# A change to a kernel

A Trainium2 kernel in raw Bass. Each change is traced through the code before it is run; then its result is given, and at the end why.

## The inputs

From the reference program:

~~~python
D_MODEL = 1024
BATCH = 1
SEQ = 256
DEPTH = 1
D_RNN = 1024
RNN_BLOCKS = 16
RNN_BLOCK = D_RNN // RNN_BLOCKS
CONV_W = 4
RGLRU_C = 8.0
N_HEADS = 8
HEAD_DIM = 64
V_DIM = 2 * HEAD_DIM
ATT_QK = N_HEADS * 2 * HEAD_DIM
ATT_V = N_HEADS * V_DIM
Q_BLOCK = 128
N_BRANCH = 2
D_IN = 2 * D_RNN + 2 * ATT_QK + ATT_V + N_BRANCH * D_MODEL
NUM_BUCKETS = 32
MAX_EXACT = NUM_BUCKETS // 2
MAX_DISTANCE = 128
N_EXPERTS = 32
TOP_K = 4
D_FF = D_MODEL
SWIGLU_LIMIT = 7.0
SWIGLU_ALPHA = 1.702
MOE_BLOCK = 128
EPS = 1e-6
NEG_INF = -1e30
kernel_name = 'hybrid_rglru_diffattn_moe_block'
_drawn_inputs = setup_inputs
def setup_inputs(seed: int = 0) -> dict:
    key = jax.random.key(seed)
    ks = jax.random.split(key, 32)
    L = DEPTH
    def nrm(k, shape, scale):
        return jax.random.normal(k, shape, jnp.float32) * scale
    a0 = jax.random.uniform(ks[9], (L, D_RNN), jnp.float32, 0.9, 0.999)
    return {
        'x': nrm(ks[0], (BATCH, SEQ, D_MODEL), 1.0),
        'norm_mix_g': 1.0 + nrm(ks[1], (L, D_MODEL), 0.05),
        'w_in': nrm(ks[2], (L, D_MODEL, D_IN), D_MODEL ** -0.5),
        'conv_w': nrm(ks[3], (L, CONV_W, D_RNN), CONV_W ** -0.5),
        'conv_b': nrm(ks[4], (L, D_RNN), 0.02),
        'w_rg_a': nrm(ks[5], (L, RNN_BLOCKS, RNN_BLOCK, RNN_BLOCK), RNN_BLOCK ** -0.5),
        'b_rg_a': nrm(ks[6], (L, RNN_BLOCKS, RNN_BLOCK), 0.02),
        'w_rg_x': nrm(ks[7], (L, RNN_BLOCKS, RNN_BLOCK, RNN_BLOCK), RNN_BLOCK ** -0.5),
        'b_rg_x': nrm(ks[8], (L, RNN_BLOCKS, RNN_BLOCK), 0.02),
        'lru_lambda': jnp.log(a0) - jnp.log1p(-a0),
        'diff_lambda_q1': nrm(ks[10], (L, HEAD_DIM), 0.1),
        'diff_lambda_k1': nrm(ks[11], (L, HEAD_DIM), 0.1),
        'diff_lambda_q2': nrm(ks[12], (L, HEAD_DIM), 0.1),
        'diff_lambda_k2': nrm(ks[13], (L, HEAD_DIM), 0.1),
        'subln_g': 1.0 + nrm(ks[14], (L, V_DIM), 0.05),
        'rel_bias_table': nrm(ks[15], (NUM_BUCKETS, N_HEADS), 0.3),
        'w_proj_rnn': nrm(ks[16], (L, D_RNN, D_MODEL), D_RNN ** -0.5),
        'w_proj_att': nrm(ks[17], (L, ATT_V, D_MODEL), ATT_V ** -0.5),
        'w_out': nrm(ks[18], (L, D_MODEL, D_MODEL), D_MODEL ** -0.5),
        'norm_ffn_g': 1.0 + nrm(ks[19], (L, D_MODEL), 0.05),
        'w_router': nrm(ks[20], (L, D_MODEL, N_EXPERTS), D_MODEL ** -0.5),
        'b_router': nrm(ks[21], (L, N_EXPERTS), 0.01),
        'w_gate_e': nrm(ks[22], (L, N_EXPERTS, D_MODEL, D_FF), D_MODEL ** -0.5),
        'b_gate_e': nrm(ks[23], (L, N_EXPERTS, D_FF), 0.02),
        'w_up_e': nrm(ks[24], (L, N_EXPERTS, D_MODEL, D_FF), D_MODEL ** -0.5),
        'b_up_e': nrm(ks[25], (L, N_EXPERTS, D_FF), 0.02),
        'w_down_e': nrm(ks[26], (L, N_EXPERTS, D_FF, D_MODEL), D_FF ** -0.5),
        'b_down_e': nrm(ks[27], (L, N_EXPERTS, D_MODEL), 0.02),
        'norm_final_g': 1.0 + nrm(ks[28], (D_MODEL,), 0.05),
    }
def setup_inputs(seed=0):
    import zlib
    import numpy as np
    out = dict(_drawn_inputs(seed))
    spreads = {}
    factors = {'b_rg_a': 20.541,
     'b_rg_x': 14.037,
     'diff_lambda_q1': 4.374,
     'b_gate_e': 6.717,
     'b_up_e': 8.0,
     'b_down_e': 6.354,
     'b_router': 2.73}
    for name, (base, spread) in spreads.items():
        noise = np.random.default_rng([zlib.crc32(name.encode()), seed]).standard_normal(out[name].shape)
        drawn = base * np.exp(spread * noise) if base else spread * noise
        out[name] = __import__('jax').numpy.asarray(drawn.astype(out[name].dtype))
    for name, factor in factors.items():
        out[name] = (out[name] * factor).astype(out[name].dtype)
    return out
~~~

## The kernel

This version passes the check below. Parts that the changes do not touch are left out, as marked.

~~~python
import math
from contextlib import ExitStack
import numpy as np
import concourse.bass as bass
from concourse import mybir
F32 = mybir.dt.float32
BF16 = mybir.dt.bfloat16
I32 = mybir.dt.int32
ALU = mybir.AluOpType
ACT = mybir.ActivationFunctionType
AX_X = mybir.AxisListType.X
P = 128
D = 1024
KC = D // P
T = 256
TT = T // P
# ... lines 17 to 21 left out
NE = 32
TOPK = 4
JB = 64
JOBS = 52
# ... lines 26 to 28 left out
CH = 512
NQ = 2
KQ = KC // NQ
DIFFS = 384
EPS = 1e-6
# ... lines 34 to 39 left out
GELU_B = math.sqrt(2.0 / math.pi)
V_CONVW, V_CONVB, V_BA, V_BX, V_LAM, V_SUB, V_FFN = 0, 32, 40, 48, 56, 64, 65
# ... lines 42 to 50 stand in the diff
    return max(u for u, (m, c, _) in enumerate(UNITS) if (m, c) == STREAM[i]) + 1
def bucket_onehot():
# ... lines 53 to 69 left out
identity_ready constants_ready bias_rows_cleared bias_row_terms triangle_ready job_tiles_cleared
x_squared x_ms x_std x_normed vectors_turned vectors_ready norm_turned norm_low_ready norm_high_ready
bias_vector_done bias_vector_ready lambda_sums_ready lambda_exps_ready softplus_in
softplus_exp softplus_ready conv_ready gates_done gates_out decay_ready multiplier_in
# ... lines 74 to 82 stand in the diff
sigmoid gate_ready up_done up_clamped activation activation_turned activation_out weighted_selection
scatter_turned scatter_ready half_used down_done output_half_out output_out scattered""".split()
def hybrid_block(nc, A, out):
    with ExitStack() as ctx:
# ... lines 87 to 91 left out
        WU = sb("w_up_sb", [P, KC, D])
        WD = sb("w_down_sb", [P, KC, D])
        wst = WD[:, :, :].rearrange("p a n -> p (a n)").rearrange("p (s k n) -> p s k n", s=2, k=KC)
# ... lines 95 to 103 left out
        iT = tile(5)
# ... lines 105 to 114 left out
        x2 = tile(8, TT)
        x2p = tile(10, TT)
# ... lines 117 to 120 left out
        gfrow = WU[:, 0, :]
        brow, brest = WU[:, 4:7, :], WU[:, 7, :]
        xT = tile(4)
        xgT = arena[:, 4, 0:1024].rearrange("p (k n) -> p k n", k=KC)
        avT = [tile(4, 4, 1024, 512), tile(4, 4, 1536, 512)]
        gm, sg, uc, av = (arena[:, 5, 512 * n:512 * (n + 1)] for n in range(4))
        result = tile(10, TT)
        ys = [arena[:, 11, 0:512], arena[:, 11, 512:1024]]
        scat = arena[:, 11, D:D + 512].rearrange("p (h t n) -> p h t n", h=2, t=TT)
        junk = arena[:, 11, D + CH:D + 2 * CH]
# ... lines 131 to 133 left out
        r_log, r_gt, r_eq, r_rank, r_exp = (rt(64 * n, TT, NE) for n in range(5))
        r_mask, r_gate = rt(320, TT, NE), rt(384, TT, NE)
        r_max, r_nmx, r_ngt, r_need = rt(448, TT, 8), rt(464, TT), rt(466, TT), rt(468, TT)
# ... lines 137 to 142 left out
        ident = sb("ident", [P, P])
        ones = sb("ones", [P, T])
        iota_slot = sb("iota_slot", [P, 2 * JB])
# ... lines 146 to 152 left out
        wr = sb("wr", [P, KC, NE])
        brb = sb("brb", [P, NE])
        g2T = sb("g2T", [P, NQ, KQ])
# ... lines 156 to 158 left out
        small = sb("small", [P, TT, 8])
# ... lines 160 to 166 left out
        tri = wm[:, 0:P]
        selw = wm[:, :].rearrange("p (t n) -> p t n", t=TT)
        sel = wT[:, 0:TT * P].rearrange("p (t n) -> p t n", t=TT)
        columns = lamv[:, :, :].rearrange("p a n -> p (a n)")
        jcol = columns[:, 0:TT * JOBS].rearrange("p (t n) -> p t n", t=TT)
# ... lines 172 to 175 left out
        both = [ctx.enter_context(nc.psum_tensor(f"banks{i}", [P, 2, 512], F32)) for i in (2, 4)]
        last = [ctx.enter_context(nc.psum_tensor(f"bank{i}", [P, 512], F32)) for i in (6, 7)]
        bank = edge + [two[:, n, :] for two in both for n in range(2)] + last
        def halves(ps):
# ... lines 180 to 186 stand in the diff
        chunk_loaded = [sem("chunk_loaded_0"), sem("chunk_loaded_1")]
        half_loaded = [[sem(f"ring_{n}_loaded_{q}") for q in range(NQ)] for n in range(RING)]
# ... lines 189 to 197 left out
        def _(eng):
            for t in range(TT):
                eng.dma_start(hn[:, t, :], A["x"][0, t * P:(t + 1) * P, :]).then_inc(s[f"x_loaded_{t}"], 16)
            eng.dma_start(gain[:, :], A["norm_mix_g"].rearrange("l (c p) -> (l c) p", p=P)).then_inc(s["gain_loaded"], 16)
            def chunk(i):
                m, c = STREAM[i]
# ... lines 204 to 210 stand in the diff
                              ).then_inc(chunk_loaded[i % 2], 16)
            chunk(0)
            for r, a in ((V_CONVB, A["conv_b"]), (V_LAM, A["lru_lambda"])):
# ... lines 214 to 219 left out
            eng.dma_start(pv[V_SUB:V_SUB + 1, :], A["subln_g"]).then_inc(s["vectors_loaded"], 16)
# ... lines 221 to 228 left out
            for g, name in enumerate(["w_rg_a", "w_rg_x"]):
                for half in range(2):
                    src = A[name][0].rearrange("(n b) c d -> b c n d", b=2)[half]
# ... lines 232 to 244 left out
            eng.dma_start(tb[:, :, :], shifted).then_inc(s["bias_tile_loaded"], 16)
            def expert_load(m, slot, q, expert):
# ... lines 247 to 252 stand in the diff
                    eng.wait_ge(s["bias_rows_cleared"], 1)
                    for copy in range(3):
                        rows = slice(copy * NE, (copy + 1) * NE)
                        for m, name in enumerate(["b_gate_e", "b_up_e", "b_down_e"]):
# ... lines 257 to 265 stand in the diff
                if i == STREAM.index(("patt", 1)):
                    eng.wait_ge(s["att_ready"], 4)
# ... lines 268 to 281 stand in the diff
                return bass.ds(e, 1)
            def second_down(it, i, expert):
                for q in range(NQ):
                    eng.wait_ge(job["half_used"], it * (12 * BODY) + (12 * i + q + 1))
                    expert_load("w_down_e", pair_slot(i, 5), q, expert)
            def next_pair(it, i, first, second):
                for x, m, expert in ((6, "w_gate_e", first), (7, "w_up_e", first), (8, "w_gate_e", second),
                                     (9, "w_up_e", second), (10, "w_down_e", first)):
                    for q in range(NQ):
                        eng.wait_ge(job["half_used"], it * (12 * BODY) + (12 * i + 2 * (x - 5) + q + 1))
# ... lines 292 to 312 left out
        def _(eng):
# ... lines 314 to 340 left out
            eng.tensor_copy(bpart, brow).then_inc(s["bias_row_terms"], 1)
            second, third = slice(NE, 2 * NE), slice(2 * NE, 3 * NE)
            for m in range(3):
                done = 1 + 4 * m
# ... lines 345 to 350 left out
                eng.tensor_copy(bpart[third, m, :], brest[third]).then_inc(s["bias_row_terms"], 1)
# ... lines 352 to 355 left out
                eng.tensor_copy(bpart[third, m, :], brest[third]).then_inc(s["bias_row_terms"], 1)
# ... lines 357 to 363 left out
        def _(eng):
            for t in range(TT):
                eng.wait_ge(s[f"x_loaded_{t}"], 16)
                eng.activation(tile(2 + t)[:, 0:4, :].rearrange("p a b -> p (a b)"), hn[:, t, :], ACT.Square,
                               scale=D ** -0.5, accum_out=small[:, t, 0:1]).then_inc(s["x_squared"], 1)
# ... lines 369 to 381 left out
            def unit_out(u):
                m, c, b = UNITS[u]
                ps = bank[u % 2]
# ... lines 385 to 401 left out
            for n in range(KC):
                eng.wait_ge(s["gates_done"], n + 1)
                for b in range(2):
                    g, c = n // 4, 2 * (n % 4) + b
                    col = (V_BA, V_BX)[g] + c
# ... lines 407 to 459 left out
            def square(part, t, c, n, squared, junk):
                if n > 0:
                    eng.wait_ge(squared, n)
                eng.activation(junk, part, ACT.Square, scale=D ** -0.5,
                               accum_out=small[:, t, c:c + 1]).then_inc(squared, 1)
            def root(t, name):
                eng.wait_ge(s[f"{name}_ms"], t + 1)
                eng.activation(small[:, t, 3:4], small[:, t, 2:3], ACT.Sqrt).then_inc(s[f"{name}_std"], 1)
            def exps_of_logits(t):
                eng.wait_ge(s["top_ready"], t + 1)
# ... lines 470 to 488 stand in the diff
            eng.activation(st[:, 0, 1:2], ones[:, 0:1], ACT.Sigmoid)
            eng.wait_ge(s["table_turned"], 1)
            eng.activation(slotT, bank[3][0:NE, 0:T], ACT.Copy)
            eng.activation(gateT, bank[3][0:NE, T:2 * T], ACT.Copy).then_inc(s["table_out"], 1)
            eng.wait_ge(s["job_table_ready"], 1)
            turns = eng.value_load(jobi[0:1, JOBS:JOBS + 1], min_val=3, max_val=5)
            def one_pair(it, i):
                def sigmoid(b):
# ... lines 497 to 499 left out
                    eng.activation(sg, gm, ACT.Sigmoid, scale=SWIGLU_ALPHA).then_inc(job["sigmoid"], 1)
                def activation_out(b):
                    eng.wait_ge(job["activation_turned"], it * (2 * BODY) + (2 * i + b + 2))
                    eng.activation(avT[b], quarters(bank[0 if b else 3]), ACT.Copy).then_inc(job["activation_out"], 1)
# ... lines 504 to 511 stand in the diff
                eng.wait_ge(job["scatter_turned"], it * BODY + (i + 2))
                eng.activation(scat, bank[3][:, :].rearrange("p (h t n) -> p h t n", h=2, t=TT), ACT.Copy
# ... lines 514 to 532 left out
        def _(eng):
            count = [0]
            def link(ins):
                count[0] += 1
                ins.then_inc(dve_order, 1)
                eng.wait_ge(dve_order, count[0])
# ... lines 539 to 695 left out
            def expert_onehot(b, n):
                eng.tensor_scalar(ohb[b], ones[:, 0:JB], ohj[:, n], None, ALU.mult).then_inc(job["expert_onehot"], 1)
            eng.wait_ge(s["merged"], 4)
            expert_onehot(0, slice(0, 1))
            def mean_square(t, name, count):
                eng.wait_ge(s[f"{name}_squared"], count)
# ... lines 702 to 771 stand in the diff
            for b in range(2, T // JB):
                ins = eng.scalar_tensor_tensor(out=novf, in0=total, scalar=float(b * JB), in1=novf, op0=ALU.is_gt,
                                               op1=ALU.add)
# ... lines 775 to 811 left out
            def one_pair(it, i, another=True):
# ... lines 813 to 833 left out
                first = iota_slot[:, :].rearrange("p (a b) -> p a b", a=2)
                for t in range(TT):
                    blocks = selw[:, t, :].rearrange("p (a b) -> p a b", a=3)
# ... lines 837 to 860 left out
            for t in range(TT):
# ... lines 862 to 869 stand in the diff
                eng.wait_ge(s["result_inverse"], t + 1)
                eng.wait_ge(s["result_gained"], 2 * t + 2)
                eng.tensor_scalar(result[:, t, 0:CH], result[:, t, 0:CH], small[:, t, 4:5], None, ALU.mult
                                  ).then_inc(s["fin_low"], 1)
        @block.tensor
        def _(eng):
            eng.wait_ge(s["identity_ready"], 2)
            eng.wait_ge(s["gain_loaded"], 16)
            eng.transpose(bank[7][:, 0:KC], gain[:, :], ident[0:KC, 0:KC]).then_inc(s["gain_turned"], 1)
            def turn(src, t, ready, turned):
                for half in range(2):
                    eng.wait_ge(ready[half], t + 1)
                    for c in range(4):
                        f = 4 * half + c
                        ins = eng.transpose(bank[2 + 2 * t + half][:, c * P:(c + 1) * P], src[:, t, f * P:(f + 1) * P],
                                            ident[:, :])
# ... lines 886 to 892 stand in the diff
                    eng.wait_ge(chunk_loaded[i % 2], 16 * (i // 2 + 1))
# ... lines 894 to 903 stand in the diff
                    for n in range(2):
                        for k in range(KC):
                            if ready is not None and n == 0:
                                eng.wait_ge(*ready(k))
                            ins = eng.matmul(ps[:, n * T:(n + 1) * T], w[:, k, (2 * b + n) * P:(2 * b + n + 1) * P],
# ... lines 909 to 918 stand in the diff
            for n in range(4):
                product(unit("xr") + n, rhs=hT, ready=None if n else lambda k: (
                    (s["norm_low_ready"], KC // 2 + k + 1) if k < KC // 2 else (s["norm_high_ready"], k + 1)))
                if n == 0:
                    eng.wait_ge(s["gain_ready"], 1)
                    eng.wait_ge(s["vectors_loaded"], 16 * 7)
                    eng.transpose(bank[7][:, 0:NV], pv[:, :], ident[0:NV, 0:NV]).then_inc(s["vectors_turned"], 1)
# ... lines 926 to 987 left out
            for n in range(4):
                eng.matmul(bank[2 + n][:, :], ones[:, 0:P], osq[:, 2 * n:2 * n + 2, :].rearrange("p a b -> p (a b)"),
                           start=True, stop=True).then_inc(s["heads_summed"], 1)
            for n in range(1, 4):
# ... lines 992 to 1060 stand in the diff
                    ins = eng.matmul(ps[b * JB:(b + 1) * JB, :], lhsT, w[:, h * CH:(h + 1) * CH], **flags)
# ... lines 1062 to 1071 stand in the diff
                w = ring[pair_slot(i, x)]
                eng.wait_ge(half_loaded[pair_slot(i, x)][q], pair_turn(it, i, x))
                for k in range(q * KQ, (q + 1) * KQ):
                    ins = pair(ps, block_of(avT[b], k), w[:, k, :], swap=b, start=(k == 0), stop=False)
                ins.then_inc(job["half_used"], 1)
            def add_bias(b, row, ps, done, swap=0):
                pair(ps, ohb[b], bpart[:, row, :], swap=swap, start=False, stop=True).then_inc(job[done], 1)
# ... lines 1079 to 1082 left out
            def late_columns():
# ... lines 1084 to 1091 left out
                               start=True, stop=True)
                eng.matmul(bank[2][0:1, 256:256 + JOBS], ecol[:, :], ohj[0:NE, :], start=True, stop=True
# ... lines 1094 to 1128 stand in the diff
                turn_activation(bank[3])
                contraction(it, i, 2, 1, bank[0], 1)
                eng.wait_ge(job["expert_onehot"], jobs + 2)
# ... lines 1132 to 1162 left out
                eng.wait_ge(job["output_half_out"], jobs + 2)
                for t in range(TT):
                    for h in range(2):
                        if (t, h) == (0, 1):
                            eng.wait_ge(job["output_out"], jobs + 2)
                        eng.matmul(bank[4 + 2 * t + h][:, :], scat[:, h, t, :], ys[h], start=False,
                                   stop=True, skip_group_check=True).then_inc(job["scattered"], 1)
                if another:
                    for q in range(NQ):
                        eng.wait_ge(job["input_high" if q else "input_low"], pairs + 2)
# ... lines 1173 to 1178 stand in the diff
            one_pair(turns, 0, False)
_INS = ["x", "norm_mix_g", "w_in", "conv_w", "conv_b", "w_rg_a", "b_rg_a", "w_rg_x", "b_rg_x", "lru_lambda",
# ... lines 1181 to 1183 left out
def kernel(**inputs):
# ... lines 1185 to 1194 left out
    result = nc.dram_tensor("out_0", (1, T, D), F32, kind="ExternalOutput").ap()
# ... lines 1196 to 1198 left out
~~~

## The check

Each version is built for the chip and then run in the instruction-level simulator with its race detector on. The run must end, and the outputs must be finite and agree with the reference within bounds. A version can fail by a data race, a semaphore race, a deadlock, NaN or inf, wrong values, a read of memory that it has not written, or a refusal by the build. The simulator fills memory that was never written with NaN and refuses most reads of bytes that still belong to an earlier tile.

## Change 1, to the kernel above

~~~diff
--- before.py
+++ after.py
@@ -42,9 +42,9 @@
 NV = 73
 MIX = ["xr", "v", "q", "k", "gr", "g0", "g1"]
 COLUMN = {"xr": 0, "gr": D, "q": 2 * D, "k": 3 * D, "v": 4 * D, "g0": 5 * D, "g1": 6 * D}
-STREAM = [(m, c) for m in MIX + ["prnn", "patt", "out"] for c in range(D // CH)]
-UNITS = ([(m, c, b) for m, c in STREAM if m != "out" for b in range(2)]
-         + [("out", c, t) for c in range(D // CH) for t in range(TT)])
+STREAM = [(m, c) for m in MIX + ["prnn", "patt"] for c in range(D // CH)]
+UNITS = [(m, c, b) for m, c in STREAM for b in range(2)]
+PIECES = [(0, 0, CH), (0, CH, CH), (1, 0, CH), (1, CH, CH // 2), (1, CH + CH // 2, CH // 2)]
 def unit(name, n=0):
     return [i for i, (m, _, _) in enumerate(UNITS) if m == name][n]
 def units_through(i):
@@ -74,9 +74,10 @@
 multiplier_ready scan_ready gelu_square gelu_in gelu_tanh rnn_ready
 scores_done scores_ready exps_done weights_ready weights_turned weights_out head_done head_out
 heads_squared heads_summed heads_ms heads_std att_ready merged mixed
-unit_done unit_out projection_out router_scaled
+unit_done unit_out projection_out out_loaded_0 out_loaded_1 out_done router_scaled
 mixed_squared mixed_ms mixed_std ffn_turned ffn_low_out ffn_high_out
 logits_done top_ready route_exps mask_ready slots_done slot_columns_ready early_selection counts_done overflow_ready ends_done
+first_gathered first_input
 weight_ready table_turned table_out jobs_ready late_columns_done job_table_ready
 result_gained result_squared result_ms result_std result_inverse fin_low fin_high""".split()
 JOB_SIGNALS = """selection gathered_low gathered_high input_low input_high expert_onehot gate_done gate_clamped
@@ -180,7 +181,13 @@
             return ps[:, :].rearrange("p (a b) -> p a b", a=2)
         def quarters(ps):
             return ps[:, :].rearrange("p (a b) -> p a b", a=4)
-        slot_place = [bank[7][:, 0:NE], bank[0][:, 2 * NE:3 * NE]]
+        def by_step(src):
+            return src.rearrange("s (c p) -> s c p", c=KQ)
+        def columns_of(src):
+            return src.rearrange("s (p c) -> s c p", c=KQ)
+        slot_place = [bank[5][:, 0:NE], bank[4][:, 0:NE]]
+        turned_bank = [bank[6], bank[6], bank[7], bank[7], bank[6]]
+        out_weights = [wst[:, 0], WU[:, 0:KQ, :].rearrange("p a n -> p (a n)").rearrange("p (k n) -> p k n", k=KC)]
         scratch = nc.dram_tensor("bias_scratch", (H, DIFFS), F32, kind="Internal").ap()
         s = {n: sem(n) for n in SIGNALS}
         job = {n: sem(f"job_{n}") for n in JOB_SIGNALS}
@@ -204,7 +211,7 @@
                 if m in COLUMN:
                     w, col = A["w_in"][0], COLUMN[m] + c * CH
                 else:
-                    w, col = A[{"prnn": "w_proj_rnn", "patt": "w_proj_att", "out": "w_out"}[m]][0], c * CH
+                    w, col = A[{"prnn": "w_proj_rnn", "patt": "w_proj_att"}[m]][0], c * CH
                 if i >= 2:
                     eng.wait_ge(s["unit_done"], units_through(i - 2))
                 eng.dma_start(wst[:, i % 2], w[:, col:col + CH].rearrange("(k p) n -> p k n", p=P)
@@ -247,6 +254,9 @@
                 rows = D // NQ
                 src = A[m][0][expert, q * rows:(q + 1) * rows, :].rearrange("a (p k) n -> p (a k) n", p=P)
                 eng.dma_start(ring[slot][:, q * KQ:(q + 1) * KQ, :], src).then_inc(half_loaded[slot][q], 16)
+            def out_chunk(c):
+                eng.dma_start(out_weights[c], A["w_out"][0][:, c * CH:(c + 1) * CH].rearrange("(k p) n -> p k n", p=P)
+                              ).then_inc(s[f"out_loaded_{c}"], 16)
             for i in range(4, len(STREAM)):
                 chunk(i)
                 if i == 5:
@@ -257,9 +267,10 @@
                             eng.dma_start(brow[rows, m, :], A[name][0]).then_inc(s["bias_rows_loaded"], 16)
                 if i == STREAM.index(("gr", 0)):
                     expert_load("w_gate_e", 0, 0, slice(0, 1))
-                    expert_load("w_up_e", 1, 0, slice(0, 1))
                 if i == STREAM.index(("gr", 1)):
                     expert_load("w_gate_e", 0, 1, slice(0, 1))
+                if i == STREAM.index(("prnn", 0)):
+                    out_chunk(1)
                 if i == STREAM.index(("prnn", 1)):
                     eng.wait_ge(s["rnn_ready"], 1)
                     expert_load("w_gate_e", 2, 1, slice(1, 2))
@@ -268,14 +279,19 @@
                     for t in range(TT):
                         eng.dma_start(x2[:, t, :], A["x"][0, t * P:(t + 1) * P, :]).then_inc(s["x_again_loaded"], 16)
                     expert_load("w_gate_e", 2, 0, slice(1, 2))
-                    expert_load("w_up_e", 3, 0, slice(1, 2))
-                    eng.wait_ge(s["bias_row_terms"], 13)
-                    expert_load("w_up_e", 1, 1, slice(0, 1))
-            for q in range(NQ):
-                eng.wait_ge(s["unit_done"], unit("out", 2 * q + 1) + 1)
-                expert_load("w_down_e", 4, q, slice(0, 1))
-            eng.wait_ge(s["sums_opened"], 4)
-            eng.wait_ge(s["residual_copied"], 4)
+            eng.wait_ge(s["unit_done"], unit("patt", 1) + 1)
+            out_chunk(0)
+            expert_load("w_up_e", 3, 0, slice(1, 2))
+            eng.wait_ge(s["bias_row_terms"], 13)
+            expert_load("w_up_e", 1, 1, slice(0, 1))
+            eng.wait_ge(s["unit_done"], unit("patt", 3) + 1)
+            expert_load("w_down_e", 4, 1, slice(0, 1))
+            eng.wait_ge(s["out_done"], 3)
+            expert_load("w_down_e", 4, 0, slice(0, 1))
+            eng.wait_ge(s["out_done"], len(PIECES))
+            expert_load("w_up_e", 1, 0, slice(0, 1))
+            eng.wait_ge(s["ffn_turned"], len(PIECES))
+            eng.wait_ge(s["residual_copied"], len(PIECES))
             expert_load("w_up_e", 3, 1, slice(1, 2))
             def expert_of(n):
                 e = eng.value_load(jobi[0:1, n:n + 1] if isinstance(n, int) else jobi[0:1, bass.ds(n, 1)], min_val=0, max_val=NE - 1)
@@ -470,19 +486,19 @@
                 eng.activation(r_exp[:, t, :], r_log[:, t, :], ACT.Exp, bias=r_nmx[:, t:t + 1]
                                ).then_inc(s["route_exps"], 1)
             eng.wait_ge(s["merged"], 4)
-            for n in range(4):
-                c, t = divmod(n, TT)
+            for n, (t, lo, wide) in enumerate(PIECES):
+                part = x2[:, t, lo:lo + wide]
                 eng.wait_ge(s["mixed"], n + 1)
-                square(x2[:, t, c * CH:(c + 1) * CH], t, c, n, s["mixed_squared"], junk)
-                if c == 0:
-                    eng.wait_ge(s["ffn_turned"], t + 1)
-                    eng.activation(xT[:, 0:4, t * P:(t + 1) * P], quarters(bank[2 + t]), ACT.Copy
+                square(part, t, (0, 1, 0, 1, 5)[n], n, s["mixed_squared"], junk[:, 0:wide])
+                if n in (0, 2):
+                    eng.wait_ge(s["ffn_turned"], n + 1)
+                    eng.activation(xT[:, 0:4, t * P:(t + 1) * P], quarters(turned_bank[n]), ACT.Copy
                                    ).then_inc(s["ffn_low_out"], 1)
-                else:
+                if n in (1, 4):
                     root(t, "mixed")
-                eng.activation(x2p[:, t, c * CH:(c + 1) * CH].rearrange("s (c p) -> s c p", c=KQ),
-                               x2[:, t, c * CH:(c + 1) * CH].rearrange("s (p c) -> s c p", c=KQ), ACT.Copy
-                               ).then_inc(s["residual_copied"], 1)
+                q, first = lo // CH, lo % CH // KQ
+                eng.activation(x2p[:, t, q * CH:(q + 1) * CH].rearrange("s (c p) -> s c p", c=KQ)[:, :, first:first + wide // KQ],
+                               part.rearrange("s (p c) -> s c p", c=KQ), ACT.Copy).then_inc(s["residual_copied"], 1)
             eng.activation(st[:, 0, 0:1], ones[:, 0:1], ACT.Exp)
             for t in range(TT):
                 exps_of_logits(t)
@@ -504,8 +520,10 @@
                 def output_out(b):
                     ps = bank[1 if b else 3]
                     eng.wait_ge(job["down_done"], it * (2 * BODY) + (2 * i + b + 1))
-                    eng.activation(ys[1 - b][JB:P], ps[JB:P, :], ACT.Copy).then_inc(job["output_half_out"], 1)
-                    eng.activation(ys[b][0:JB], ps[0:JB, :], ACT.Copy).then_inc(job["output_out"], 1)
+                    eng.activation(by_step(ys[1 - b][JB:P]), columns_of(ps[JB:P, :]), ACT.Copy
+                                   ).then_inc(job["output_half_out"], 1)
+                    eng.activation(by_step(ys[b][0:JB]), columns_of(ps[0:JB, :]), ACT.Copy
+                                   ).then_inc(job["output_out"], 1)
                 sigmoid(0)
                 activation_out(0)
                 sigmoid(1)
@@ -702,70 +720,87 @@
                 eng.tensor_scalar(small[:, t, 2:3], small[:, t, 0:1], small[:, t, 1:2], EPS, ALU.add, ALU.add
                                   ).then_inc(s[f"{name}_ms"], 1)
             def mix(n):
-                c, t = divmod(n, TT)
-                eng.wait_ge(s["unit_done"], unit("out", n) + 1)
-                part = x2[:, t, c * CH:(c + 1) * CH]
-                eng.scalar_tensor_tensor(out=part, in0=bank[n % 2][:, :], scalar=0.5, in1=part, op0=ALU.mult,
+                t, lo, wide = PIECES[n]
+                eng.wait_ge(s["out_done"], n + 1)
+                part = x2[:, t, lo:lo + wide]
+                eng.scalar_tensor_tensor(out=part, in0=bank[n % 2][:, 0:wide], scalar=0.5, in1=part, op0=ALU.mult,
                                          op1=ALU.add).then_inc(s["mixed"], 1)
-            def turned_out(t):
-                eng.wait_ge(s["ffn_turned"], t + 3)
-                eng.tensor_copy(xT[:, 4:8, t * P:(t + 1) * P], quarters(bank[2 + t])).then_inc(s["ffn_high_out"], 1)
+            def turned_out(n):
+                t, lo, wide = PIECES[n]
+                blocks = slice(lo // P, (lo + wide) // P)
+                eng.wait_ge(s["ffn_turned"], n + 1)
+                eng.tensor_copy(xT[:, blocks, t * P:(t + 1) * P], quarters(turned_bank[n])[:, 0:wide // P]
+                                ).then_inc(s["ffn_high_out"], 1)
             def top(t):
                 eng.wait_ge(s["mixed_std"], t + 1)
                 link(eng.reciprocal(small[:, t, 4:5], small[:, t, 3:4]))
                 eng.wait_ge(s["logits_done"], t + 1)
-                link(eng.scalar_tensor_tensor(out=r_log[:, t, :], in0=bank[0][:, t * NE:(t + 1) * NE],
+                link(eng.scalar_tensor_tensor(out=r_log[:, t, :], in0=bank[1][:, t * NE:(t + 1) * NE],
                                               scalar=small[:, t, 4:5], in1=brb[:, :], op0=ALU.mult, op1=ALU.add))
                 link(eng.max(r_max[:, t, :], r_log[:, t, :]))
             def choose(t):
                 fourth = r_max[:, t, TOPK - 1:TOPK]
                 link(eng.tensor_scalar(r_gt[:, t, :], r_log[:, t, :], fourth, None, ALU.is_gt))
-                eng.tensor_reduce(r_ngt[:, t:t + 1], r_gt[:, t, :], AX_X, ALU.add)
-                link(eng.tensor_scalar(r_eq[:, t, :], r_log[:, t, :], fourth, None, ALU.is_equal))
-                eng.tensor_scalar(r_need[:, t:t + 1], r_ngt[:, t:t + 1], -1.0, float(TOPK), ALU.mult, ALU.add)
-                link(eng.tensor_tensor_scan(r_rank[:, t, :], ones[:, 0:NE], r_eq[:, t, :], 0.0, ALU.mult, ALU.add))
-                link(eng.scalar_tensor_tensor(out=r_rank[:, t, :], in0=r_rank[:, t, :], scalar=r_need[:, t:t + 1],
+                eng.tensor_scalar(r_eq[:, t, :], r_log[:, t, :], fourth, None, ALU.is_equal)
+                link(eng.tensor_reduce(r_ngt[:, t:t + 1], r_gt[:, t, :], AX_X, ALU.add))
+                link(eng.tensor_tensor_scan(r_rank[:, t, :], ones[:, 0:NE], r_eq[:, t, :], r_ngt[:, t:t + 1],
+                                            ALU.mult, ALU.add))
+                link(eng.scalar_tensor_tensor(out=r_rank[:, t, :], in0=r_rank[:, t, :], scalar=float(TOPK),
                                               in1=r_eq[:, t, :], op0=ALU.is_le, op1=ALU.mult))
                 eng.tensor_tensor(r_mask[:, t, :], r_gt[:, t, :], r_rank[:, t, :], ALU.add
                                   ).then_inc(s["mask_ready"], 1)
+            def slots_in(t):
+                eng.tensor_tensor(jcol[:, t, 0:NE], slot_place[t], r_mask[:, t, :], ALU.mult
+                                  ).then_inc(s["slot_columns_ready"], 1)
                 eng.tensor_scalar(r_nmx[:, t:t + 1], r_max[:, t, 0:1], -1.0, None, ALU.mult
                                   ).then_inc(s["top_ready"], 1)
-            def slots_in(t):
+            def select_first(t):
+                eng.wait_ge(s["mask_ready"], t + 1)
+                link(eng.tensor_scalar(r_gate[:, t, 0:2], r_mask[:, t, 0:2], small[:, t, 4:5], None, ALU.mult))
                 eng.wait_ge(s["slots_done"], t + 1)
-                eng.wait_ge(s["mask_ready"], t + 1)
-                eng.tensor_tensor(jcol[:, t, 0:NE], slot_place[t], r_mask[:, t, :], ALU.mult
-                                  ).then_inc(s["slot_columns_ready"], 1)
+                for b in range(2):
+                    ins = eng.tensor_scalar(sel[:, t, b * JB:(b + 1) * JB], iota_slot[:, 0:JB], slot_place[t][:, b:b + 1],
+                                            r_gate[:, t, b:b + 1], ALU.is_equal, ALU.mult)
+                return ins
             def select(t, jobs):
                 for b in range(2):
                     ins = eng.tensor_scalar(sel[:, t, b * JB:(b + 1) * JB], iota_slot[:, 0:JB], jcol[:, t, jobs[b]],
                                             small[:, t, 4:5], ALU.is_equal, ALU.mult)
                 return ins
-            def input_in(q, ps, done):
-                scale = g2T[:, q, :].rearrange("p (c a) -> p c a", a=1).to_broadcast([P, KQ, P])
-                eng.tensor_tensor(xgT[:, q * KQ:(q + 1) * KQ, :], quarters(ps), scale, ALU.mult).then_inc(done, 1)
-            first_jobs = [slice(0, 1), slice(1, 2)]
+            def input_in(q, ps, done, steps=slice(0, KQ)):
+                count = steps.stop - steps.start
+                scale = g2T[:, q, steps].rearrange("p (c a) -> p c a", a=1).to_broadcast([P, count, P])
+                eng.tensor_tensor(xgT[:, q * KQ + steps.start:q * KQ + steps.stop, :], quarters(ps)[:, steps], scale,
+                                  ALU.mult).then_inc(done, 1)
             eng.wait_ge(s["x_again_loaded"], 16 * TT)
-            for n in range(3):
-                mix(n)
-            turned_out(0)
-            mean_square(0, "mixed", 3)
+            mix(0)
+            mix(1)
+            turned_out(1)
+            mean_square(0, "mixed", 2)
             top(0)
             choose(0)
+            mix(2)
+            select_first(0).then_inc(s["early_selection"], 1)
             mix(3)
-            slots_in(0)
-            eng.wait_ge(s["slot_columns_ready"], 1)
-            select(0, first_jobs).then_inc(s["early_selection"], 1)
-            turned_out(1)
-            mean_square(1, "mixed", 4)
+            turned_out(3)
+            eng.wait_ge(s["mixed_squared"], 4)
+            link(eng.tensor_scalar(small[:, 1, 6:7], small[:, 1, 0:1], small[:, 1, 1:2], EPS, ALU.add, ALU.add))
+            mix(4)
+            turned_out(4)
+            eng.wait_ge(s["mixed_squared"], 5)
+            eng.tensor_tensor(small[:, 1, 2:3], small[:, 1, 6:7], small[:, 1, 5:6], ALU.add).then_inc(s["mixed_ms"], 1)
             top(1)
             choose(1)
-            slots_in(1)
-            eng.wait_ge(s["slot_columns_ready"], 2)
-            select(1, first_jobs).then_inc(job["selection"], 1)
+            select_first(1).then_inc(job["selection"], 1)
             eng.wait_ge(s["ffn_norm_loaded"], 16)
-            for q in range(NQ):
-                eng.wait_ge(job["gathered_high" if q else "gathered_low"], 1)
-                input_in(q, bank[2 + q], job["input_high" if q else "input_low"])
+            eng.wait_ge(s["first_gathered"], 1)
+            input_in(0, bank[2], s["first_input"], slice(0, KQ // 2))
+            eng.wait_ge(job["gathered_low"], 1)
+            input_in(0, bank[2], job["input_low"], slice(KQ // 2, KQ))
+            eng.wait_ge(job["gathered_high"], 1)
+            input_in(1, bank[3], job["input_high"])
+            for t in range(TT):
+                slots_in(t)
             eng.wait_ge(s["counts_done"], 1)
             total = bank[1][0:NE, 0:1]
             link(eng.tensor_scalar(novf, total, float(JB), None, ALU.is_gt))
@@ -862,8 +897,8 @@
                 for h in range(2):
                     eng.wait_ge(job["scattered"], turns * (4 * BODY) + (2 * t + h + 1))
                     part = slice(h * CH, (h + 1) * CH)
-                    eng.tensor_tensor(result[:, t, part], bank[4 + 2 * t + h][:, :], gfrow[:, part], ALU.mult
-                                      ).then_inc(s["result_gained"], 1)
+                    eng.tensor_tensor(columns_of(result[:, t, part]), by_step(bank[4 + 2 * t + h][:, :]),
+                                      columns_of(gfrow[:, part]), ALU.mult).then_inc(s["result_gained"], 1)
                 mean_square(t, "result", 2 * t + 2)
                 eng.wait_ge(s["result_std"], t + 1)
                 eng.reciprocal(small[:, t, 4:5], small[:, t, 3:4]).then_inc(s["result_inverse"], 1)
@@ -886,7 +921,7 @@
                     ins.then_inc(turned, 1)
             for t in range(TT):
                 turn(hn, t, [s["x_normed"]] * 2, s["norm_turned"])
-            def product(u, rhs=None, lhsT=None, ready=None, between={}):
+            def product(u, rhs=None, lhsT=None, ready=None):
                 m, c, b = UNITS[u]
                 i = STREAM.index((m, c))
                 if b == 0:
@@ -894,10 +929,8 @@
                 if u >= 2:
                     if u - 2 < unit("prnn"):
                         eng.wait_ge(s["unit_out"], u - 1)
-                    elif u - 2 < unit("out"):
+                    else:
                         eng.wait_ge(s["projection_out"], u - 1 - unit("prnn"))
-                    else:
-                        eng.wait_ge(s["mixed"], u - 1 - unit("out"))
                 w = wst[:, i % 2]
                 ps = bank[u % 2]
                 if rhs is not None:
@@ -909,10 +942,6 @@
                                              rhs[:, k, :], start=(k == 0), stop=(k == KC - 1))
                 else:
                     for k in range(KC):
-                        if k in between:
-                            between[k]()
-                        if ready is not None:
-                            eng.wait_ge(*ready(k))
                         ins = eng.matmul(ps[:, :], lhsT[:, k, b * P:(b + 1) * P], w[:, k, :],
                                          start=(k == 0), stop=(k == KC - 1))
                 ins.then_inc(s["unit_done"], 1)
@@ -992,69 +1021,92 @@
                 product(unit("prnn", n), rhs=yrT)
             for n in range(4):
                 product(unit("patt", n), rhs=yaT, ready=None if n else lambda k: (s["att_ready"], k // 2 + 1))
+            def out_product(n, between={}):
+                t, lo, wide = PIECES[n]
+                c = lo // CH
+                eng.wait_ge(s[f"out_loaded_{c}"], 16)
+                if n < 2:
+                    eng.wait_ge(s["projection_out"], unit("patt", 2 + n) + 1 - unit("prnn"))
+                else:
+                    eng.wait_ge(s["mixed"], n - 1)
+                if n == 3:
+                    eng.wait_ge(s["mask_ready"], 1)
+                for k in range(KC):
+                    if k in between:
+                        between[k]()
+                    if n == 0:
+                        eng.wait_ge(s["merged"], k // 2 + 1)
+                    ins = eng.matmul(bank[n % 2][:, 0:wide], iT[:, k, t * P:(t + 1) * P],
+                                     out_weights[c][:, k, lo - c * CH:lo - c * CH + wide], start=(k == 0), stop=(k == KC - 1))
+                ins.then_inc(s["out_done"], 1)
             def turn_mixed(n):
-                c, t = divmod(n, TT)
+                t, lo, wide = PIECES[n]
                 eng.wait_ge(s["mixed"], n + 1)
-                if c == 1:
-                    eng.wait_ge(s["ffn_low_out"], t + 1)
-                for k in range(4):
-                    ins = eng.transpose(bank[2 + t][:, k * P:(k + 1) * P], x2[:, t, c * CH + k * P:c * CH + (k + 1) * P],
+                if n == 1:
+                    eng.wait_ge(s["ffn_low_out"], 1)
+                if n == 3:
+                    eng.wait_ge(s["ffn_low_out"], 2)
+                if n == 4:
+                    eng.wait_ge(s["ffn_high_out"], 1)
+                for k in range(wide // P):
+                    ins = eng.transpose(turned_bank[n][:, k * P:(k + 1) * P], x2[:, t, lo + k * P:lo + (k + 1) * P],
                                         ident[:, :])
                 ins.then_inc(s["ffn_turned"], 1)
-            def logits(t, c):
-                eng.wait_ge(s["ffn_high_out" if c else "ffn_low_out"], t + 1)
-                for k in range(4 * c, 4 * c + 4):
-                    ins = eng.matmul(bank[0][:, t * NE:(t + 1) * NE], xT[:, k, t * P:(t + 1) * P], wr[:, k, :],
+            def logits(t, steps):
+                for k in steps:
+                    ins = eng.matmul(bank[1][:, t * NE:(t + 1) * NE], xT[:, k, t * P:(t + 1) * P], wr[:, k, :],
                                      start=(k == 0), stop=(k == KC - 1))
-                if c == 1:
-                    ins.then_inc(s["logits_done"], 1)
-            def slots(t):
-                eng.wait_ge(s["mask_ready"], t + 1)
-                place = slot_place[t]
-                for earlier in range(t):
-                    eng.matmul(place, ones[:, 0:P], r_mask[:, earlier, :], start=(earlier == 0), stop=False)
-                eng.matmul(place, tri, r_mask[:, t, :], start=(t == 0), stop=True).then_inc(s["slots_done"], 1)
+                return ins
+            def logits_first():
+                eng.wait_ge(s["router_scaled"], 1)
+                eng.wait_ge(s["ffn_high_out"], 1)
+                logits(0, range(KC)).then_inc(s["logits_done"], 1)
+            def logits_second():
+                eng.wait_ge(s["ffn_low_out"], 2)
+                logits(1, range(0, 4))
+            def slots_first():
+                eng.wait_ge(s["triangle_ready"], 2)
+                eng.wait_ge(s["mask_ready"], 1)
+                eng.matmul(slot_place[0], tri, r_mask[:, 0, :], start=True, stop=True).then_inc(s["slots_done"], 1)
             def open_sum(t, h):
-                eng.matmul(bank[4 + 2 * t + h][:, :], ident[:, :], x2[:, t, h * CH:(h + 1) * CH],
-                           start=True, stop=True, skip_group_check=True).then_inc(s["sums_opened"], 1)
+                eng.matmul(bank[4 + 2 * t + h][:, :], ident[:, :], x2p[:, t, h * CH:(h + 1) * CH],
+                           start=True, stop=True, skip_group_check=True)
             def every_fourth(src, c):
                 return src.rearrange("s (p c) -> s c p", c=KQ)[:, c, :]
-            def gather(q, ps, t):
-                for c in range(KQ):
+            def gather(q, ps, t, steps=range(KQ)):
+                for c in steps:
                     ins = eng.matmul(ps[:, c * P:(c + 1) * P], x2p[:, t, q * CH + c * P:q * CH + (c + 1) * P], sel[:, t, :],
                                      start=(t == 0 and c == 0), stop=(t == TT - 1), skip_group_check=True)
                 return ins
-            def logits_first():
-                eng.wait_ge(s["router_scaled"], 1)
-                logits(0, 0)
-                logits(0, 1)
-            product(unit("out", 0), lhsT=iT, ready=lambda k: (s["merged"], k // 2 + 1))
-            product(unit("out", 1), lhsT=iT)
-            turn_mixed(0)
-            product(unit("out", 2), lhsT=iT)
-            turn_mixed(1)
-            product(unit("out", 3), lhsT=iT, between={2: lambda: turn_mixed(2), 5: logits_first})
-            eng.wait_ge(s["triangle_ready"], 2)
-            slots(0)
-            logits(1, 0)
-            turn_mixed(3)
-            open_sum(0, 0)
-            logits(1, 1)
+            out_product(0)
+            out_product(1, {2: lambda: turn_mixed(0)})
+            out_product(2, {2: lambda: turn_mixed(1), 5: logits_first})
+            out_product(3, {1: slots_first, 3: lambda: turn_mixed(2)})
+            out_product(4, {3: lambda: turn_mixed(3), 5: logits_second})
+            eng.wait_ge(s["ffn_high_out"], 2)
+            logits(1, range(4, 6))
+            turn_mixed(4)
             eng.wait_ge(s["early_selection"], 1)
-            eng.wait_ge(s["residual_copied"], 3)
-            gather(0, bank[2], 0)
+            eng.wait_ge(s["residual_copied"], 2)
+            gather(0, bank[2], 0, range(0, 2))
+            eng.wait_ge(s["ffn_high_out"], 3)
+            logits(1, range(6, KC)).then_inc(s["logits_done"], 1)
+            gather(0, bank[2], 0, range(2, KQ))
             gather(1, bank[3], 0)
-            open_sum(1, 0)
-            slots(1)
-            open_sum(0, 1)
+            eng.matmul(slot_place[1], ones[:, 0:P], r_mask[:, 0, :], start=True, stop=False)
+            eng.wait_ge(s["mask_ready"], 2)
+            eng.matmul(slot_place[1], tri, r_mask[:, 1, :], start=False, stop=True).then_inc(s["slots_done"], 1)
             eng.wait_ge(job["selection"], 1)
-            eng.wait_ge(s["residual_copied"], 4)
-            gather(0, bank[2], 1).then_inc(job["gathered_low"], 1)
-            gather(1, bank[3], 1).then_inc(job["gathered_high"], 1)
-            for t in range(TT):
-                ins = eng.matmul(bank[1][0:NE, 0:1], r_mask[:, t, :], ones[:, 0:1], start=(t == 0), stop=(t == TT - 1))
-            ins.then_inc(s["counts_done"], 1)
-            open_sum(1, 1)
+            eng.wait_ge(s["residual_copied"], len(PIECES))
+            gather(0, bank[2], 1, range(0, 2)).then_inc(s["first_gathered"], 1)
+            gather(0, bank[2], 1, range(2, KQ)).then_inc(job["gathered_low"], 1)
+            def gather_rest():
+                gather(1, bank[3], 1).then_inc(job["gathered_high"], 1)
+            def counts():
+                eng.wait_ge(job["input_low"], 1)
+                for t in range(TT):
+                    ins = eng.matmul(bank[1][0:NE, 0:1], r_mask[:, t, :], ones[:, 0:1], start=(t == 0), stop=(t == TT - 1))
+                ins.then_inc(s["counts_done"], 1)
             def pair(ps, lhsT, w, swap=0, **flags):
                 for h in range(2):
                     b = h ^ swap
@@ -1062,10 +1114,12 @@
                 return ins
             def block_of(turned, k):
                 return turned[:, k % 4, (k // 4) * JB:(k // 4 + 1) * JB]
-            def contraction(it, i, x, b, ps, q):
+            def contraction(it, i, x, b, ps, q, between={}):
                 w = ring[pair_slot(i, x)]
                 eng.wait_ge(half_loaded[pair_slot(i, x)][q], pair_turn(it, i, x))
                 for k in range(q * KQ, (q + 1) * KQ):
+                    for work in between.get(k, ()):
+                        work()
                     ins = pair(ps, xgT[:, k, b * JB:(b + 1) * JB], w[:, k, :], start=(k == 0), stop=False)
                 ins.then_inc(job["half_used"], 1)
             def down(it, i, x, b, ps, q):
@@ -1094,35 +1148,39 @@
                            ).then_inc(s["late_columns_done"], 1)
             eng.sem_inc(job["activation_turned"], 1)
             eng.sem_inc(job["scatter_turned"], 1)
-            eng.wait_ge(job["input_low"], 1)
-            contraction(0, 0, 0, 0, bank[0], 0)
+            eng.wait_ge(s["first_input"], 1)
+            contraction(0, 0, 0, 0, bank[0], 0, {2: (gather_rest, counts)})
+            eng.wait_ge(job["input_high"], 1)
+            contraction(0, 0, 0, 0, bank[0], 1)
+            eng.wait_ge(s["bias_row_terms"], 13)
+            eng.wait_ge(job["expert_onehot"], 1)
+            add_bias(0, 0, bank[0], "gate_done")
             eng.wait_ge(s["overflow_ready"], 1)
             for copy in range(3):
                 rows = slice(copy * NE, (copy + 1) * NE)
                 eng.matmul(bank[2][rows, 0:1], tri[0:NE, 0:NE], novf, start=True, stop=True)
                 eng.matmul(bank[2][rows, 2:3], ident[0:NE, 0:NE], novf, start=True, stop=True)
             eng.matmul(bank[2][0:1, 1:2], ones[0:NE, 0:1], novf, start=True, stop=True).then_inc(s["ends_done"], 1)
-            eng.wait_ge(job["input_high"], 1)
             eng.wait_ge(s["slot_columns_ready"], TT)
+            open_sum(0, 0)
             eng.wait_ge(s["weight_ready"], TT)
             for t in range(TT):
                 eng.transpose(bank[3][0:NE, t * P:(t + 1) * P], jcol[:, t, 0:NE], ident[:, :])
                 ins = eng.transpose(bank[3][0:NE, T + t * P:T + (t + 1) * P], r_gate[:, t, :], ident[:, :])
             ins.then_inc(s["table_turned"], 1)
-            contraction(0, 0, 0, 0, bank[0], 1)
-            eng.wait_ge(s["bias_row_terms"], 13)
-            eng.wait_ge(job["expert_onehot"], 1)
-            add_bias(0, 0, bank[0], "gate_done")
+            contraction(0, 0, 1, 0, bank[1], 0)
             eng.wait_ge(s["table_out"], 1)
             eng.wait_ge(s["jobs_ready"], 1)
             late_columns()
+            open_sum(0, 1)
+            contraction(0, 0, 1, 0, bank[1], 1)
+            add_bias(0, 1, bank[1], "up_done")
+            open_sum(1, 0)
+            open_sum(1, 1)
             eng.wait_ge(s["job_table_ready"], 1)
             turns = eng.value_load(jobi[0:1, JOBS:JOBS + 1], min_val=3, max_val=5)
             def one_pair(it, i, another=True):
                 jobs, pairs = it * (2 * BODY) + 2 * i, it * BODY + i
-                contraction(it, i, 1, 0, bank[1], 0)
-                contraction(it, i, 1, 0, bank[1], 1)
-                add_bias(0, 1, bank[1], "up_done")
                 eng.wait_ge(job["gate_clamped"], jobs + 1)
                 contraction(it, i, 2, 1, bank[0], 0)
                 eng.wait_ge(job["activation"], jobs + 1)
@@ -1173,6 +1231,9 @@
                         contraction(it, i, 6, 0, bank[0], q)
                     eng.wait_ge(job["expert_onehot"], jobs + 3)
                     add_bias(0, 0, bank[0], "gate_done")
+                    for q in range(NQ):
+                        contraction(it, i, 7, 0, bank[1], q)
+                    add_bias(0, 1, bank[1], "up_done")
             with eng.Fori(0, turns) as it:
                 for i in range(BODY):
                     one_pair(it, i)
~~~

### Trace

1. The diff, in order.
 - `STREAM`/`UNITS` lose "out"; `PIECES` has five pieces, widths 512, 512, 512, 256, 256.
 - New signals: `out_loaded_0/1`, `out_done`, `first_gathered`, `first_input`.
 - `slot_place` moves to banks 5 and 4. `turned_bank` is 6, 6, 7, 7, 6. `out_weights` uses `wst[:, 0]` and `WU[:, 0:KQ]`.
 - DMA queue: out chunks, and later loads of slots 1, 3, 4.
 - ScalarE: loop over pieces; `output_out` permutes columns.
 - VectorE: `mix`, `turned_out`, `choose`, `slots_in`, `select_first`, split `input_in`, permuted result.
 - TensorE: `out_product`, five turns, split logits and gathers, `open_sum` from `x2p`, and the up contraction moved to the end of the previous pair.

2. Weight memory. `wst[:, 0]` is WD rows 0 to 3. Chunk 16, ("patt", 0), is read there by patt units 0 and 1; `eng.wait_ge(s["unit_done"], unit("patt", 1) + 1)` precedes `out_chunk(0)`. WD rows 4 to 7 hold chunk 17, released by patt unit 3 before `expert_load("w_down_e", 4, 1, ...)`. Pieces 0 and 2 are the only c=0 pieces, so `out_done` >= 3 frees `wst[:, 0]`. Pieces 1, 3, 4 use WU rows 0 to 3, and `out_done` >= 5 precedes the up load there. WU rows 4 to 7 are the bias rows, guarded by `bias_row_terms` 13. This closes.

3. Banks 0 and 1 in the out products. There are 28 mix units, so prnn starts at 28 and patt at 32. Piece 0 waits `projection_out` >= 7 (unit 34, bank 0), piece 1 waits 8 (unit 35, bank 1). Piece 2 waits `mixed` 1, piece 3 `mixed` 2, piece 4 `mixed` 3.
 `logits_first` writes bank 1 inside piece 2. Is piece 1 already consumed? It waits `ffn_high_out` 1, which VectorE gives after `mix(1)`. Piece 3 then overwrites those logits, but waits `mask_ready` 1, after `top(0)` read them. `logits_second` follows `turn_mixed(3)`, which waited `mixed` 4, so bank 1 is free. Closed.

4. Turn banks. Piece 1 in bank 6 waits `ffn_low_out` 1; piece 3 in bank 7 waits `ffn_low_out` 2; piece 4 in bank 6 waits `ffn_high_out` 1, the read of piece 1. Piece 4 maps to blocks 6 and 7 of `xT` and reads quarters 0 and 1. The remaining logits wait `ffn_high_out` 2 and 3. Every turn is ordered against its bank's reader.

5. Could this ring of waits deadlock? VectorE runs mix 0, mix 1, then `ffn_turned` 2; TensorE gives it at k=2 of piece 2, needing `mixed` 2 and ScalarE's first low copy. Then mean 0, root 0, logits 0, mask 0; piece 3 starts, `slots_first` at k=1, and `turn_mixed(2)` at k=3 after `mix(2)`. VectorE's `select_first(0)` needs only `slots_done` 1. Piece 4 at k=3 needs `mixed` 4, which `mix(3)` gives after piece 3. The last turn needs `mixed` 5. No cycle.

6. Routing arithmetic. The scan starts at `r_ngt` and adds equals; comparison with 4 equals the former rank against 4 minus `ngt`. `link` after the reduce orders `r_ngt`; the unlinked `r_eq` is in front of it on the strict FIFO engine. `select_first` multiplies the match by mask times inverse root, equal to the old masked slot comparison, since iota values that match an unselected token get weight 0. Its scalar pointer is in PSUM; the Trainium skill's PSUM page says pointer scalars do not count toward the one-PSUM-tensor limit. Closed.

7. Norm pieces. Token tile 1 uses `small` columns 0, 1, 5; VectorE sums column 6 = 0 + 1 + EPS, then adds column 5 after `mixed_squared` 5. `x2p` for piece 4 gets `first` = 256 // 4 = 64, width 64. Correct.

8. The split gather. TensorE runs
 `gather(0, bank[2], 1, range(0, 2)).then_inc(s["first_gathered"], 1)`
 and next
 `gather(0, bank[2], 1, range(2, KQ)).then_inc(job["gathered_low"], 1)`.
 VectorE runs `eng.wait_ge(s["first_gathered"], 1)` and `input_in(0, bank[2], s["first_input"], slice(0, KQ // 2))`.
 Does anything hold TensorE's second half until that read ends? There is no wait between the two gathers. `first_input` is awaited only later, before the first contraction. VectorE reads columns 0 to 255 of bank 2 on all partitions while TensorE writes columns 256 to 511 of bank 2 on all partitions. The bytes differ, but the bank and all four quadrants are the same. The Trainium skill's PSUM page states that a TensorE write with a VectorE read on one bank and quadrant collides, also at disjoint columns, and must be guarded by bank. This is an unordered conflicting pair.

9. Is the overlap real in time? The first increment fires at completion of the step c=1 matmul; two fp32 matmuls of 128 columns are already behind it. VectorE has issued its earlier work (`select_first(1)` gave `selection`, on which TensorE waited) and needs only `ffn_norm_loaded`, loaded early. It sits at the wait, so nothing orders its read after the two writes. The finding stands.

10. Remaining banks. `counts` writes bank 1 long after `top(1)`; the up contraction into bank 1 follows `overflow_ready`, after the reads of `total`. `open_sum(0, 0)` writes bank 4 and `open_sum(0, 1)` bank 5 after `slot_columns_ready` 2. Banks 6 and 7 follow `ffn_high_out` 3. The `gather_rest` work in bank 3 has no earlier VectorE read to meet. All ordered.

11. Pair loop. The half order stays gate, up, then the rest, so `half_used` counts keep their meaning: up is still halves 3 and 4. The moved `contraction(it, i, 7, 0, bank[1], q)` follows waits on `output_out` jobs+2 and `input_high` pairs+2. The bodies of `pair_turn` and `pair_slot` are left out, but they already serve x = 6. Closed.

12. Column order. `ys`, `x2p` and the sums all use step-major order; the final `columns_of(result)` from `by_step(bank)` undoes it, with `gfrow` in the same view. Values agree.

13. Weighing. Waits, values and memory reuse close. The single fault is step 8: bank 2 read by VectorE while TensorE continues writing it, ordered by nothing. Its uncertainty is only whether the detector acts on the bank or on bytes; the bank rule is the hardware's rule, so a race report is the forecast.

Verdict before the run: it fails with a data race (chance of passing: 35 in 100).

### Result

The version failed with a data race.

~~~text
PsumBankConflict: PSUM bank conflict (core 0): DVE READ(banks2) and the earlier PE WRITE(banks2) both use PSUM bank 2, partitions 0-31, and nothing orders them: the earlier instruction is PE instruction #750 and engine DVE is only synchronized with PE instructions through #748.
Prior Instruction I-3492 :  PE Matmult out=[dt.float32@banks2_set+384:[[1024, 128], [1, 128]]] in=[dt.float32@wT_set+128:[[384, 128], [1, 128]], dt.float32@arena_set+21888:[[24576, 128], [1, 128]]] start_tensor_calc=False stop_tensor_calc=True tile_size=(128, 128) tile_position=(0, 0)  update:S[job_gathered_low]++1
Current Instruction I-1884 : DVE TensorTensor wait:S[first_gathered]>=1 out=[dt.float32@arena_set+8192:[[24576, 128], [1, 256]]] in=[dt.float32@banks2_set:[[1024, 128], [1, 256]], dt.float32@g2T_set:[[8, 128], [1, 2], [0, 128]]] op=AluOpType.mult  update:S[first_input]++1
~~~

## Trying a fix

Step 8 found this fault. PE #750, the prior instruction, writes `banks2` from column 384 and raises `job_gathered_low`; DVE's I-1884 waits only on `first_gathered`, covering PE through #748. A repair must order the halves or, keeping the early read, separate their banks; bank 7 is idle between `turned_out(3)` and `open_sum(1, 1)`.

~~~diff
--- before.py
+++ after.py
@@ -797,5 +797,5 @@
             input_in(0, bank[2], s["first_input"], slice(0, KQ // 2))
             eng.wait_ge(job["gathered_low"], 1)
-            input_in(0, bank[2], job["input_low"], slice(KQ // 2, KQ))
+            input_in(0, bank[7], job["input_low"], slice(KQ // 2, KQ))
             eng.wait_ge(job["gathered_high"], 1)
             input_in(1, bank[3], job["input_high"])
@@ -1077,5 +1077,5 @@
                 for c in steps:
                     ins = eng.matmul(ps[:, c * P:(c + 1) * P], x2p[:, t, q * CH + c * P:q * CH + (c + 1) * P], sel[:, t, :],
-                                     start=(t == 0 and c == 0), stop=(t == TT - 1), skip_group_check=True)
+                                     start=(t == 0 and c == steps.start), stop=(t == TT - 1), skip_group_check=True)
                 return ins
             out_product(0)
@@ -1092,5 +1092,5 @@
             eng.wait_ge(s["ffn_high_out"], 3)
             logits(1, range(6, KC)).then_inc(s["logits_done"], 1)
-            gather(0, bank[2], 0, range(2, KQ))
+            gather(0, bank[7], 0, range(2, KQ))
             gather(1, bank[3], 0)
             eng.matmul(slot_place[1], ones[:, 0:P], r_mask[:, 0, :], start=True, stop=False)
@@ -1100,5 +1100,5 @@
             eng.wait_ge(s["residual_copied"], len(PIECES))
             gather(0, bank[2], 1, range(0, 2)).then_inc(s["first_gathered"], 1)
-            gather(0, bank[2], 1, range(2, KQ)).then_inc(job["gathered_low"], 1)
+            gather(0, bank[7], 1, range(2, KQ)).then_inc(job["gathered_low"], 1)
             def gather_rest():
                 gather(1, bank[3], 1).then_inc(job["gathered_high"], 1)
~~~

VectorE now reads bank 2 while TensorE writes bank 7. Before its first gather TensorE has waited `ffn_low_out` 2 and `ffn_high_out` 3, so bank 7's readers are done; `counts` waits `input_low` before `open_sum(1, 1)`. The start at `steps.start` clears bank 7's bits at c=2 and leaves full gathers unchanged. The added risk is a wrong accumulation start. A second hidden fault, in the pair loop or the moved weight loads, weighs more, but most printed waits close. Chance of passing: 82 in 100.

The patched version passed the check.

Separate banks do not order the halves: VectorE's early read and TensorE's later writes are still unordered, but they no longer share a bank, and the pass bears out that this is enough for the check. The patched version was not run on a chip. The patch cures the fault and keeps the early read, giving up only bank 7's idle time. One phrase needs correcting: "Before its first gather TensorE has waited" fits bank 7 but not bank 2, since the first gather into bank 2 precedes the wait for `ffn_high_out` 3. That left-out gathers are unchanged rests on unprinted lines.

## Why change 1 failed

The deciding rule is on the Trainium skill's PSUM page: accesses by different engines to one bank and quadrant must be ordered, whatever the columns. Before the change VectorE waited for `gathered_low`, raised after the last gather into bank 2, so no write was left to meet its read.

A chip would be exposed too (not run): the page measures `PSUM_COLLISION`, with wrong data in colliding reads, at disjoint columns as well.

The trace in hindsight. The forecast was right. Step 8 decided it: it found no wait between the two gathers and applied the bank rule. Step 9 added that VectorE would already sit at the wait, which is a timing judgement; the missing order alone suffices. The result settles step 13's doubt: the detector judges by bank and partitions, since the reported columns do not overlap. Step 11 rested on the left-out bodies of `pair_turn` and `pair_slot`. The patched version keeps the rest of the change, so its pass is consistent with the closings of the other steps.

To carry over. When a producer's signal is split so that a consumer starts on half of a PSUM bank, check whether the other half is still being written by another engine in the same bank and quadrant; disjoint columns do not make that safe.
